# A change to a kernel

A Trainium2 kernel in raw Bass for eight cores. Each change is traced through the code before it is run; then its result is given, and at the end why.

## The inputs

From the reference program:

~~~python
D_MODEL = 1024
BATCH = 16
SEQ = 256
DEPTH = 2
DEC_BATCH = 2
DEC_SEQ = 1024
GRID_W = 64
N_RET_HEADS = 4
RET_DK = 128
RET_DV = 256
RET_CHUNK = 128
N_GMLP_GROUPS = 4
GMLP_CH = 128
GMLP_CHUNK = 128
RET_QK_W = N_RET_HEADS * RET_DK
RET_V_W = N_RET_HEADS * RET_DV
GMLP_W = N_GMLP_GROUPS * GMLP_CH
EVEN_IN_W = 2 * RET_QK_W + 2 * RET_V_W + 2 * GMLP_W
EVEN_OUT_W = RET_V_W + GMLP_W
CONV_CH = D_MODEL
CONV_K = 3
D_FF = 4 * D_MODEL
N_MOD = 6
EPS = 1e-6
def setup_inputs(seed: int = 0) -> dict:
    key = jax.random.key(seed)
    ks = jax.random.split(key, 32)
    nrm = lambda k, shape, s: jax.random.normal(k, shape, jnp.float32) * s
    d = D_MODEL
    inp = {}
    inp["x_prompt"] = nrm(ks[0], (BATCH, SEQ, d), 1.0)
    inp["x_sample"] = nrm(ks[1], (DEC_BATCH, DEC_SEQ, d), 1.0)
    inp["state_l0_ret"] = nrm(ks[2], (DEC_BATCH, 2, N_RET_HEADS, RET_DK, RET_DV), 0.5)
    inp["c"] = nrm(ks[3], (DEC_BATCH, d), 1.0)
    inp["c_ctx"] = nrm(ks[4], (d,), 1.0)
    inp["l0_norm1"] = 1.0 + nrm(ks[5], (d,), 0.1)
    inp["l0_w_in"] = nrm(ks[6], (d, EVEN_IN_W), d ** -0.5)
    inp["l0_ret_decay_exp"] = (5.0 + jnp.arange(N_RET_HEADS, dtype=jnp.float32))[None, :] + nrm(ks[7], (2, N_RET_HEADS), 0.1)
    inp["l0_gmlp_ws"] = nrm(ks[8], (N_GMLP_GROUPS, GMLP_CHUNK, GMLP_CHUNK), GMLP_CHUNK ** -0.5)
    inp["l0_gmlp_b"] = 1.0 + nrm(ks[9], (N_GMLP_GROUPS, GMLP_CHUNK), 0.1)
    inp["l0_w_out"] = nrm(ks[10], (EVEN_OUT_W, d), EVEN_OUT_W ** -0.5)
    inp["l0_norm2"] = 1.0 + nrm(ks[11], (d,), 0.1)
    inp["l0_w_mod"] = nrm(ks[12], (d, N_MOD * d), 0.5 * d ** -0.5)
    inp["l0_b_mod"] = nrm(ks[13], (N_MOD * d,), 0.02)
    inp["l0_ffn_w1"] = nrm(ks[14], (d, D_FF), d ** -0.5)
    inp["l0_ffn_w2"] = nrm(ks[15], (D_FF, d), D_FF ** -0.5)
    inp["l1_norm1"] = 1.0 + nrm(ks[16], (d,), 0.1)
    inp["l1_w_in"] = nrm(ks[17], (d, 3 * CONV_CH), d ** -0.5)
    inp["l1_conv_w"] = nrm(ks[18], (CONV_K, CONV_CH), CONV_K ** -0.5)
    inp["l1_w_out"] = nrm(ks[19], (CONV_CH, d), CONV_CH ** -0.5)
    inp["l1_norm2"] = 1.0 + nrm(ks[20], (d,), 0.1)
    inp["l1_w_mod"] = nrm(ks[21], (d, N_MOD * d), 0.5 * d ** -0.5)
    inp["l1_b_mod"] = nrm(ks[22], (N_MOD * d,), 0.02)
    inp["l1_ffn_w1"] = nrm(ks[23], (d, D_FF), d ** -0.5)
    inp["l1_ffn_w2"] = nrm(ks[24], (D_FF, d), D_FF ** -0.5)
    inp["final_norm"] = 1.0 + nrm(ks[25], (d,), 0.1)
    return inp
~~~

## The kernel

This version passes the check below. Parts that the changes do not touch are left out, as marked.

~~~python
import numpy as np
import concourse.bass as bass
import concourse.mybir as mybir
from concourse.bass_utils import run_bass_kernel_spmd
F32 = mybir.dt.float32
BF16 = mybir.dt.bfloat16
AF = mybir.ActivationFunctionType
OP = mybir.AluOpType
D = 1024
NT = 768
HW = 784
EPS = 1e-6
# ... lines 13 to 16 left out
GRPS = [(0, 512, 0), (512, 768, 1)]
SEGS = [(2, 256), (4, 64)]
# ... lines 19 to 25 left out
    def up(self, *key, by=1):
        self.n += by
        self.counts[(self.name,) + key] = self.n
        return self.h, by
    def at(self, *key):
        return self.h, self.counts.get((self.name,) + key, 1)
# ... lines 32 to 51 left out
def weight_stream():
# ... lines 53 to 59 left out
    for l in (0, 1):
        if l == 1:
            placed = 0
            for m in range(8):
                while placed < (3 * m + 2) // 4 + 1:
                    s.append(("in1", 1, placed))
                    placed += 1
                if m in MODS_IN1:
                    s.append(("mod",) + MODS_IN1[m])
            s += [("out1", 1, b) for b in range(2)]
        for b in range(8):
            s.append(("w1", l, b))
            if b in MODS_W1[l]:
                s.append(("mod",) + MODS_W1[l][b])
        for m in range(8):
            s.append(("w2", l, m))
            if l == 0 and m in MODS_W2:
                s.append(("mod",) + MODS_W2[m])
# ... lines 78 to 80 left out
    for key in BEHIND:
# ... lines 82 to 84 left out
def _build(nc, counts):
    def din(name, shape):
        return nc.dram_tensor(name, list(shape), F32, kind="ExternalInput").ap()
    xin = din("xin", [128, 8, NT])
# ... lines 89 to 107 left out
    W[("out1", 1)] = din("l1_w_out", [2, 128, 4096])
    y_out = nc.dram_tensor("y", [D, NT], F32, kind="ExternalOutput").ap()
    ns_out = nc.dram_tensor("ns", [2, 2, 4, 128, 256], F32, kind="ExternalOutput").ap()
    pos = {"at": (nc.sbuf_base + 63) // 64 * 64}
    def sb(name, shape, dt=F32):
        size = 4 if dt == F32 else 2
        for n in shape[1:]:
            size *= n
        t = nc.alloc_sbuf_tensor_at(name, list(shape), dt, offset=pos["at"])
        pos["at"] += (size + 31) // 32 * 32
        assert pos["at"] <= 229368, (name, pos["at"])
        return t
    xT = sb("xT", [128, 8, NT])
    hT = sb("hT", [128, 8, HW], BF16)
    ring = [sb(f"ring{i}", [128, 4096], BF16) for i in range(NSLOT)]
    ident = sb("ident", [128, 128])
    ones_bf = sb("ones_bf", [128, 128], BF16)
    vecAT = sb("vecAT", [128, 96])
    vecBT = sb("vecBT", [128, 80])
# ... lines 127 to 139 left out
    nsq = sb("nsq", [128, 2, NT], BF16)
    rstd = sb("rstd", [128, NT])
    wbias = [sb(f"wbias{i}", [128, 32, 2]) for i in range(3)]
    at_tq = pos["at"]
    tq = [sb(f"tq{i}", [128, NT]) for i in range(3)]
# ... lines 145 to 158 left out
    qT = sb("qT", [128, 4, NT], BF16)
    at_k = pos["at"]
    kT = sb("kT", [128, 4, NT], BF16)
# ... lines 162 to 165 left out
    uT = sb("uT", [128, 4, NT])
    zone = pos["at"]
    pos["at"] = at_u
    gmT = sb("gmT", [128, 4, 2 * NT], BF16)
    pos["at"] = at_k
    xr = sb("xr", [128, 8, NT])
# ... lines 172 to 188 left out
    onorm = sb("onorm", [128, 8, NT], BF16)
    pos["at"] = at_o
    zg = sb("zg", [128, 6, 512])
    sqR = sb("sqR", [128, 2, 2, 256], BF16)
    pos["at"] = zone + 32768
    Sfp = sb("Sfp", [128, 3, 2, 256])
    pos["at"] = base
    mixT = sb("mixT", [128, 8, NT], BF16)
    pos["at"] = at_qd
    gtmp = sb("gtmp", [128, 2, NT])
# ... lines 199 to 205 stand in the diff
    scB = sb("scB", [128, 2, D], BF16)
    prod = sb("prod", [128, 2, D], BF16)
    identb = sb("identb", [128, 128], BF16)
    macc = sb("macc", [128, 2, 4, 2])
    pos["at"] = base
    mix1T = sb("mix1T", [128, 8, NT], BF16)
    PS = [nc.alloc_psum_tensor(f"ps{i}", [128, 512], F32) for i in range(8)]
    mm = Sig(nc, "matmuls_done", counts)
    ac = Sig(nc, "activations_done", counts)
    ve = Sig(nc, "vector_done", counts)
    po = Sig(nc, "power_done", counts)
    slot = [Sig(nc, f"slot{i}_filled", counts) for i in range(NSLOT)]
    ld = {n: Sig(nc, f"{n}_loaded", counts) for n in
          ("ident", "vA", "vB", "tri", "qrow", "rde", "cols", "gws", "gb", "s0", "xo0", "xo1", "xo2") + tuple(f"x{k}" for k in range(8))}
# ... lines 220 to 225 left out
    for i, key in enumerate(stream):
# ... lines 227 to 241 left out
    def sp_program(sp):
        for k in range(0, 8, 2):
            sp.dma_start(out=xT[:, k:k + 2, :], in_=xin[:, k:k + 2, :]).then_inc(*ld[f"x{k}"].up(0, by=16))
        sp.dma_start(out=vecBT[:, :], in_=vecB[:, :]).then_inc(*ld["vB"].up(0, by=16))
# ... lines 246 to 250 left out
        sp.dma_start(out=ident[:, :], in_=ident_d[:, :]).then_inc(*ld["ident"].up(0, by=16))
# ... lines 252 to 261 left out
        for gi, (a, b_, c) in enumerate(GRPS):
# ... lines 263 to 268 left out
    def pool_program(pool):
# ... lines 270 to 286 left out
        for t in range(6):
# ... lines 288 to 291 left out
            pool.tensor_tensor(bst[:, r, 11:12], bst[:, r, 10:11], mhalf[:, 0:1], OP.pow).then_inc(*po.up("z_rstd", t))
        for i in range(15, NP):
            load(i)
    def pe_program(pe):
        readers = {b: [] for b in range(8)}
        def claim(b):
            for s in readers[b]:
                pe.wait_ge(*s)
            readers[b] = []
        def group(out, pairs):
            n = len(pairs)
            for i, (l, r) in enumerate(pairs):
                inst = pe.matmul(out, l, r, start=(i == 0), stop=(i == n - 1))
            return inst
        def transposes(items):
            for o, i_, n in items:
                inst = pe.transpose(o, i_, ident[0:n, 0:n])
            return inst
        def stats(n, k):
# ... lines 311 to 313 left out
            if k == first:
                claim(6)
                claim(7)
# ... lines 317 to 322 left out
        def modulation(l, which, half, b):
            key = ("mod", l, which, half)
            pe.wait_ge(*piece_ready(key))
            claim(b)
            w = piece(key)
            for j in range(4):
                inst = group(PS[b][:, 2 * j:2 * j + 2], [(w[:, k, j * 128:(j + 1) * 128], scT[:, k, :]) for k in range(8)])
            inst.then_inc(*mm.up("piece", key))
# ... lines 331 to 350 left out
        for half in range(2):
# ... lines 352 to 361 left out
            for k in range(4 * half, 4 * half + 4):
                pe.wait_ge(*ac.at("h", 0, k))
                pe.wait_ge(*ve.at("h", 0, k))
                for m in range(4):
                    wt = w[:, k, m * 128:(m + 1) * 128]
                    inst = pe.matmul(PS[4 + m // 2][:, m % 2 * 256:m % 2 * 256 + 256], wt, hT[:, k, 512:768], start=(k == 0 and m % 2 == 0),
                                     stop=(k == 7), skip_group_check=True)
                    if k == 7:
                        inst.then_inc(*mm.up("q", m, 1))
                    inst = pe.matmul(PS[m][:, :], wt, hT[:, k, 0:512], start=(k == 0), stop=(k == 7))
                    if k == 7:
                        inst.then_inc(*mm.up("q", m, 0))
# ... lines 374 to 377 left out
        def turned(m):
            b = 6 + m % 2
            claim(b)
            if m == 0:
                pe.wait_ge(*ld["ident"].at(0))
            pe.wait_ge(*ac.at("kf", m))
            for t in range(4):
                inst = pe.transpose(PS[b][:, t * 128:(t + 1) * 128], kf[:, m % 2, t * 128:(t + 1) * 128], ident[:, :])
            inst.then_inc(*mm.up("kt", m))
# ... lines 387 to 419 left out
        def other_kv(t):
# ... lines 421 to 429 left out
            for hv in range(2):
                if t == 0:
                    pe.wait_ge(*piece_ready(("in0", 0, IN0[f"v{hv}"])))
# ... lines 433 to 435 left out
        def other_states(t):
# ... lines 437 to 442 left out
            for h in range(4):
                pe.matmul(PS[4 + h][:, 0:256], kso[:, r, 0, h * 128:(h + 1) * 128], vo[:, r, h * 256:(h + 1) * 256],
                          start=(t == 0), stop=(t == 5), skip_group_check=True)
                inst = pe.matmul(PS[4 + h][:, 256:512], kso[:, r, 1, h * 128:(h + 1) * 128], vo[:, r, h * 256:(h + 1) * 256],
                                 start=False, stop=(t == 5), skip_group_check=True)
                if t == 5:
                    inst.then_inc(*mm.up("So", 5, h))
            if t < 5:
                inst.then_inc(*mm.up("So", t))
# ... lines 452 to 459 left out
        def v_group(i):
            t, hv = 2 * (i // 4) + i % 2, i // 2 % 2
# ... lines 462 to 464 left out
        def scores(j):
# ... lines 466 to 470 left out
            for jt in range(2):
                inst = pe.matmul(PS[4][:, jt * 256:(jt + 1) * 256], kT[:, h, s * 256 + jt * 128:s * 256 + (jt + 1) * 128],
                                 qT[:, h, s * 256:(s + 1) * 256], start=True, stop=True)
            inst.then_inc(*mm.up("scores", j))
            readers[4] = [ve.at("PT", j)]
        def out_T(j):
# ... lines 477 to 486 left out
            for et in range(2):
# ... lines 488 to 492 left out
                inst = group(PS[b][:, et * 256:(et + 1) * 256], terms)
            inst.then_inc(*mm.up("o", j))
            readers[b] = [ve.at("onorm", j)]
        def final_state(j):
# ... lines 497 to 499 left out
            for d in range(2):
                inst = group(PS[b][:, d * 256:(d + 1) * 256], [(ksc[:, 2 * s + jt, d, h * 128:(h + 1) * 128],
                                                                v_tok[:, 2 * s + jt, h * 256:(h + 1) * 256]) for jt in range(2)])
            inst.then_inc(*mm.up("S_final", j))
# ... lines 504 to 514 left out
        def spatial(t):
# ... lines 516 to 520 left out
            for g in range(4):
                inst = pe.matmul(PS[b][:, g * 128:(g + 1) * 128], zn[:, t, g * 128:(g + 1) * 128], wsT[:, g, :], start=True, stop=True)
            inst.then_inc(*mm.up("sv", t))
# ... lines 524 to 548 left out
        def g_unit(m, between=None):
# ... lines 550 to 553 left out
            for gi in (1, 0):
                a, b_, c = GRPS[gi]
                b = gbank[("g", m)][gi]
                claim(b)
# ... lines 558 to 578 left out
        def chunk(key, gi, w, m, rhs, width, ks, first, last):
            b = pbank[key] + gi
            if first:
                claim(b)
            for k in ks:
                inst = pe.matmul(PS[b][:, 0:width], w[:, k, m * 128:(m + 1) * 128], rhs(k), start=(first and k == ks[0]),
                                 stop=(last and k == ks[-1]))
            if last:
                inst.then_inc(*mm.up(*key, gi))
# ... lines 588 to 591 left out
        nA, nB = (lambda k: mix1T[:, k, 0:512]), (lambda k: mix1T[:, k, 512:768])
# ... lines 593 to 595 left out
        def mod_behind(table, at):
            if at in table and table[at][:2] not in MOD_ROWS:
                key = ("mod",) + table[at]
                modulation(*table[at], pbank[key])
        def conditions(c):
            b = pbank[("cond", c)]
            if c == 0:
                pe.wait_ge(*ve.at("identb"))
            for k in range(8):
                if k % 4 == 0:
                    claim(b + k // 4)
                inst = pe.matmul(PS[b + k // 4][:, k % 4 * 128:(k % 4 + 1) * 128], scT[:, k, c:c + 1].broadcast_to([128, 128]), identb[:, :],
                                 start=True, stop=True)
            inst.then_inc(*mm.up("cond_row", c))
            for h in range(2):
                readers[b + h] = [ve.at("cond_row", c)]
        def freed(key, *what):
            for gi in range(2):
                readers[pbank[key] + gi] = [s(gi) for s in what]
# ... lines 615 to 629 left out
        for mg in range(2):
# ... lines 631 to 633 left out
        for mg in range(2):
            chunk(("out0", mg), 1, w, mg, mB, 256, order[11:], False, True)
            chunk(("out0", mg), 0, w, mg, mA, 512, order[11:], False, True)
        for mg in range(8):
# ... lines 638 to 644 left out
            freed(key, lambda gi: ve.at("x", 1, mg, gi))
# ... lines 646 to 652 left out
        def mlp_up(l, n):
# ... lines 654 to 656 left out
            for m in range(32):
# ... lines 658 to 663 left out
                freed(key, lambda gi: ve.at("t", l, m, gi))
# ... lines 665 to 667 left out
        for mg in range(8):
# ... lines 669 to 674 left out
                chunk(key, 0, w, 0, aA, 512, list(range(28)), True, False)
                pe.wait_ge(*ac.at("a", 0, 31))
                chunk(key, 1, w, 0, aB, 256, list(range(28, 32)), False, True)
                chunk(key, 0, w, 0, aA, 512, list(range(28, 32)), False, True)
            else:
                chunk(key, 1, w, 0, aB, 256, list(range(32)), True, True)
                chunk(key, 0, w, 0, aA, 512, list(range(32)), True, True)
            freed(key, lambda gi: ve.at("x", 2, mg, gi))
            mm.mark("piece", key)
# ... lines 684 to 705 stand in the diff
        for m in range(8):
            for j, part in enumerate(("cg", "hv", "bg")):
                key = (part, m)
                u = 3 * m + j
                pk = ("in1", 1, u // 4)
                if u >= 2:
# ... lines 712 to 722 stand in the diff
        pe.wait_ge(*ve.at("mix1", 6, 0))
# ... lines 724 to 731 stand in the diff
            chunk(("out1", mg), 0, w, mg, nA, 512, [7], False, True)
        for mg in range(8):
            key = ("out1", mg)
            pk = ("out1", 1, mg // 4)
            if mg == 4:
                pe.wait_ge(*piece_ready(pk))
            if mg >= 2:
                chunk(key, 1, piece(pk), mg % 4, nB, 256, list(range(8)), True, True)
                chunk(key, 0, piece(pk), mg % 4, nA, 512, list(range(8)), True, True)
            freed(key, lambda gi: ve.at("x", 3, mg, gi))
# ... lines 742 to 746 left out
        def last_stats(gi, k):
            a, b_, c = GRPS[gi]
# ... lines 749 to 751 left out
            if k == 5:
                claim(b)
            pe.wait_ge(*(ve if k == 5 else ac).at("nsq", 4, k, gi))
            pe.matmul(PS[b][:, 0:b_ - a], ones_bf[:, :], nsq[:, k % 2, a:b_], start=(k == 5), stop=(k == 7)).then_inc(*mm.up("ss", 4, k, gi))
        def last_part(gi, mg, ks):
            pk = ("w2", 1, mg)
            b = (8 * gi + mg) % 6
            if ks[0] == 0:
                claim(b)
# ... lines 761 to 763 left out
            a, b_, c = GRPS[gi]
            for k in ks:
                inst = pe.matmul(PS[b][:, 0:b_ - a], w[:, k, :], aT[:, k, a:b_], start=(k == 0), stop=(k == 31))
            if ks[-1] == 31:
                inst.then_inc(*mm.up("w2", 1, mg, gi))
# ... lines 769 to 775 left out
        for gi in range(2):
            for mg in range(8):
# ... lines 778 to 781 left out
                elif gi == 1:
# ... lines 783 to 785 left out
    def act_program(act):
        act.wait_ge(*ld["vB"].at(0))
        for c in range(2):
            act.activation(scT[:, :, c], vecBT[:, 40 + 8 * c:48 + 8 * c], AF.Silu).then_inc(*ac.up("cond"))
# ... lines 790 to 798 left out
        def inv_rms(n, gi, *ss):
            a, b_, c = GRPS[gi]
            act.wait_ge(*mm.at("ss", n, 7, *ss))
            act.activation(rstd[:, a:b_], PS[6 + gi][:, 0:b_ - a], AF.Ln, scale=1.0 / D, bias=EPS).then_inc(*ac.up("ln", n, gi))
            act.wait_ge(*ac.at("ln", n, gi))
            act.activation(rstd[:, a:b_], rstd[:, a:b_], AF.Exp, scale=-0.5).then_inc(*ac.up("rstd", n, gi))
# ... lines 805 to 811 left out
        act.activation(lgB[:, :], rdeT[:, :], AF.Exp, scale=-float(np.log(2.0))).then_inc(*ac.up("g0"))
        act.wait_ge(*ac.at("g0"))
        act.activation(lgB[:, :], lgB[:, :], AF.Ln, scale=-1.0, bias=1.0).then_inc(*ac.up("lg"))
        act.wait_ge(*ac.at("lg"))
        for d in range(2):
            ds = slice(4 * d, 4 * d + 4)
            act.activation(c0B[:, ds], lgB[:, ds], AF.Exp, scale=colsT[:, 4 + d:5 + d]).then_inc(*ac.up("c0B"))
            for jt in range(2):
                act.activation(kd[:, jt, ds], lgB[:, ds], AF.Exp, scale=colsT[:, 2 * d + jt:2 * d + jt + 1]).then_inc(*ac.up("kd"))
            for t in range(6):
                act.activation(kdo[:, t, ds], lgB[:, ds], AF.Exp, scale=colsT[:, 6 + 2 * t + d:7 + 2 * t + d]).then_inc(*ac.up("kdo"))
        def h_out(half):
            act.wait_ge(*ve.at("Amod", 0, 0, half))
            act.wait_ge(*ve.at("mod", 0, 0, half))
            for k in range(4 * half, 4 * half + 4):
                act.wait_ge(*ve.at("xr", k))
                act.activation(hT[:, k, 0:512], xr[:, k, 0:512], AF.Identity, scale=Amod[:, 0, k, 0:1],
                               bias=mod[0][:, k, 0:1]).then_inc(*ac.up("h", 0, k))
        h_out(0)
        act.wait_ge(*ve.at("tri"))
        for h in range(4):
            if h > 0:
                act.wait_ge(*ve.at("mask", h - 1))
            for d in range(2):
                act.activation(dec[:, d, :], tp[:, d, :], AF.Exp, scale=lgB[:, 4 * d + h:4 * d + h + 1]).then_inc(*ac.up("decay", h, d))
        h_out(1)
        act.wait_ge(*ld["qrow"].at(0))
        for d in range(2):
            for h in range(4):
                act.activation(qdec[:, d, h, :], qrow[:, d, :], AF.Exp, scale=lgB[:, 4 * d + h:4 * d + h + 1]).then_inc(*ac.up("qdec"))
        for m in range(4):
            act.wait_ge(*mm.at("q", m, 0))
            act.activation(qT[:, m, 0:512], PS[m][:, :], AF.Copy).then_inc(*ac.up("qT", m))
        def k_out(m):
            b = 2 * (m % 3)
            act.wait_ge(*mm.at("k", m, 1))
            act.activation(kT[:, m, 512:768], PS[b + 1][:, 0:256], AF.Copy).then_inc(*ac.up("kTB", m))
# ... lines 849 to 854 left out
            act.activation(kf[:, m % 2, :], PS[b][:, :], AF.Copy).then_inc(*ac.up("kf", m))
        def k_turned(m):
            act.wait_ge(*mm.at("kt", m))
            src = PS[6 + m % 2][:, :].rearrange("p (s j n) -> p j s n", s=2, j=2)
            for jt in range(2):
                act.activation(ksc[:, :, 1, m * 128:(m + 1) * 128].rearrange("p (s j) n -> p j s n", j=2)[:, jt], src[:, jt], AF.Copy,
                               scale=kd[:, jt, 4 + m:5 + m]).then_inc(*ac.up("ksc", m))
# ... lines 862 to 866 left out
        def other_rms(b, bk):
# ... lines 868 to 871 left out
            act.activation(ro, PS[bk][:, 0:256], AF.Ln, scale=1.0 / D, bias=EPS).then_inc(*ac.up("oln", b))
            act.wait_ge(*ac.at("oln", b))
            act.activation(ro, ro, AF.Exp, scale=-0.5).then_inc(*ac.up("ors", b))
        def other_h(b):
# ... lines 876 to 878 left out
            for k in range(4):
                act.activation(hoN[:, b % 2, k, :], xo[:, b, k, :], AF.Identity, scale=Amod[:, 0, k, 1:2],
                               bias=mod[0][:, k, 1:2]).then_inc(*ac.up("ho", b))
        def u_out(m):
            act.wait_ge(*mm.at("u", m, 0))
            act.activation(uT[:, m, 0:512], PS[2 * ((m + 1) % 3)][:, :], AF.Copy).then_inc(*ac.up("u", m))
# ... lines 885 to 903 left out
        for t in range(6):
            for hv in range(2):
                act.wait_ge(*mm.at("vo", t, hv))
                if t >= 2 and hv == 0:
                    act.wait_ge(*mm.at("So", t - 2))
                if t == 0 and hv == 0:
                    act.wait_ge(*mm.at("kt", 3))
                act.activation(vo[:, t % 2, hv * 512:(hv + 1) * 512], PS[obank[("vo", t, hv)]][:, :], AF.Copy).then_inc(*ac.up("vo", t, hv))
# ... lines 912 to 925 left out
        def z_norm(t):
# ... lines 927 to 929 left out
            act.activation(zn[:, t, :], zg[:, t, :], AF.Identity, scale=bst[:, t, 11:12], bias=bst[:, t, 12:13]).then_inc(*ac.up("zn", t))
# ... lines 931 to 937 left out
        def v_out(t):
            act.wait_ge(*mm.at("v", t, 0))
            act.activation(v_tok[:, t, 0:512], PS[vbank[("v", 4 * (t // 2) + t % 2)]][:, :], AF.Copy).then_inc(*ac.up("v", t))
        def state_out(j):
# ... lines 942 to 946 left out
            act.activation(Sfp[:, j % 3, :, :], PS[vbank[("St", j)]][:, :].rearrange("p (d e) -> p d e", d=2), AF.Copy
# ... lines 948 to 954 left out
        def o_rms(j):
# ... lines 956 to 959 left out
            act.activation(ro, PS[7][:, j % 2 * 256:(j % 2 + 1) * 256], AF.Ln, scale=4.0 / 256.0, bias=4.0 * EPS).then_inc(*ac.up("rln", j))
            act.wait_ge(*ac.at("rln", j))
            act.activation(ro, ro, AF.Exp, scale=-0.5).then_inc(*ac.up("ror", j))
        for i in range(12):
            if i % 4 < 2:
                v_out(2 * (i // 4) + i % 4)
            if i in (2, 3):
                t = i - 2
                act.wait_ge(*mm.at("v", t, 1))
                act.activation(v_tok[:, t, 512:1024], PS[vbank[("v", i)]][:, :], AF.Copy).then_inc(*ac.up("v1", t))
# ... lines 970 to 979 left out
        def g_out(m):
            if m >= 2:
                act.wait_ge(*ve.at("mix", m - 2))
            for gi in (1, 0):
                a, b_, c = GRPS[gi]
                act.wait_ge(*mm.at("g", m, gi))
                act.activation(gtmp[:, m % 2, a:b_], PS[gbank[("g", m)][gi]][:, 0:b_ - a], AF.Tanh, scale=0.5).then_inc(*ac.up("tanh", m, gi))
# ... lines 987 to 989 left out
        def resid(n, l, ni):
            for mg in range(8):
# ... lines 992 to 997 left out
                for gi in (1, 0):
                    a, b_, c = GRPS[gi]
                    act.activation(hT[:, mg, a:b_], xT[:, mg, a:b_], AF.Copy, scale=Amod[:, l * 2 + ni, mg, c:c + 1]
# ... lines 1001 to 1005 left out
        def mlp_up(l):
            for m in range(32):
                for gi in (1, 0):
                    a, b_, c = GRPS[gi]
                    act.wait_ge(*ve.at("t", l, m, gi))
                    act.activation(rl[:, m % 2, a:b_], tq[m % 3][:, a:b_], AF.Relu, bias=wbias[2 * l][:, m, c:c + 1]
                                   ).then_inc(*ac.up("relu", l, m, gi))
                act.wait_ge(*ac.at("relu", l, m, 0))
                act.activation(aT[:, m, :], rl[:, m % 2, :], AF.Square).then_inc(*ac.up("a", l, m))
        resid(1, 0, 1)
        wait_phase(act, "gate", ve, mm)
        for j in (5, 6, 7):
# ... lines 1018 to 1031 stand in the diff
            a, b_, c = GRPS[gi]
            for mg in range(8):
                act.wait_ge(*ve.at("x", 4, mg, gi))
                if mg < 6:
                    if mg >= 2:
                        act.wait_ge(*ve.at("sqsum", 4, max(mg - 2, 1), gi))
                    act.activation(tq[mg % 2][:, a:b_], xT[:, mg, a:b_], AF.Square).then_inc(*ac.up("nsq", 4, mg, gi))
                else:
                    if mg == 7:
# ... lines 1041 to 1045 left out
    def dve_program(dve):
# ... lines 1047 to 1049 left out
        for d, sign in ((0, 1.0), (1, -1.0)):
            dve.tensor_scalar(tp[:, d, :], triT[:, :], sign, 0.0, OP.mult, OP.max).then_inc(*ve.up("tri"))
        dve.tensor_scalar(ip[:, 0, :], triT[:, :], 0.0, SDK, OP.is_ge, OP.mult).then_inc(*ve.up("ind"))
        dve.tensor_scalar(ip[:, 1, :], triT[:, :], 0.0, SDK, OP.is_le, OP.mult).then_inc(*ve.up("ind"))
        def modulation(l, which, half, b):
            j0 = which * 8 + half * 4
            dve.wait_ge(*mm.at("piece", ("mod", l, which, half)))
            for c in range(2):
                dve.tensor_tensor(mod[l][:, j0:j0 + 4, c], PS[b][:, 0:8].rearrange("p (j c) -> p j c", c=2)[:, :, c],
                                  vecAT[:, l * 48 + j0:l * 48 + j0 + 4], OP.add).then_inc(*ve.up("mod", l, which, half))
            scales(l, which, half)
        done = []
        def mod_rows(l, which, half, steps):
# ... lines 1063 to 1068 left out
            for i in steps:
# ... lines 1070 to 1072 left out
                elif done:
                    dve.wait_ge(*ve.at("mod_step", done[-1], 6 + i))
                dve.scalar_tensor_tensor(prod[:, c, :], w[:, j, :], 1.0, scB[:, c, :], OP.mult, OP.mult, accum_out=macc[:, r, j, c:c + 1]
                                         ).then_inc(*ve.up("mod_step", key, i))
            if steps[-1] == 7:
                done.append(key)
                ve.mark("piece", key)
                dve.wait_ge(*ve.at("piece", key))
                for c in range(2):
                    dve.tensor_tensor(mod[l][:, j0:j0 + 4, c], macc[:, r, :, c], vecAT[:, l * 48 + j0:l * 48 + j0 + 4], OP.add
                                      ).then_inc(*ve.up("mod", l, which, half))
                scales(l, which, half)
        def scales(l, which, half):
            j0 = which * 8 + half * 4
            if which in (1, 4):
                ni = 0 if which == 1 else 1
                dve.wait_ge(*ve.at("mod", l, which, half))
                for c in range(2):
                    dve.scalar_tensor_tensor(Amod[:, l * 2 + ni, 4 * half:4 * half + 4, c], mod[l][:, j0:j0 + 4, c], 1.0,
                                             vecBT[:, (l * 2 + ni) * 8 + 4 * half:(l * 2 + ni) * 8 + 4 * half + 4], OP.add, OP.mult
                                             ).then_inc(*ve.up("Amod", l, ni, half))
        def mod_behind(table, at):
            if at in table and table[at][:2] not in MOD_ROWS:
                modulation(*table[at], pbank[("mod",) + table[at]])
        def conditions(c):
            b = pbank[("cond", c)]
# ... lines 1099 to 1103 left out
        def x_rms(ks):
            for k in ks:
                dve.wait_ge(*ld[f"x{k // 2 * 2}"].at(0))
                dve.tensor_tensor(xr[:, k, :], xT[:, k, :], rstd[:, :], OP.mult).then_inc(*ve.up("xr", k))
        def h_out(half):
# ... lines 1109 to 1113 left out
            for k in range(4 * half, 4 * half + 4):
                dve.tensor_scalar(hT[:, k, 512:768], xr[:, k, 512:768], Amod[:, 0, k, 1:2], mod[0][:, k, 1:2], OP.mult, OP.add
                                  ).then_inc(*ve.up("h", 0, k))
        for gi in range(2):
# ... lines 1118 to 1122 left out
        dve.tensor_scalar(kdo[:, :, :], kdo[:, :, :], SDK, None, OP.mult).then_inc(*ve.up("kdo"))
        dve.tensor_scalar(kd[:, :, :], kd[:, :, :], SDK, None, OP.mult).then_inc(*ve.up("kd"))
        dve.wait_ge(*ve.at("ind"))
        for h in range(4):
            dve.wait_ge(*ac.at("decay", h, 1))
            dve.tensor_tensor(dec[:, :, :], dec[:, :, :], ip[:, :, :], OP.mult).then_inc(*ve.up("half", h))
            dve.wait_ge(*ve.at("half", h))
            for jt, x0 in ((0, 128), (1, 0)):
                dve.tensor_tensor(Mm[:, h, jt, :], dec[:, 0, x0:x0 + 256], dec[:, 1, x0:x0 + 256], OP.add).then_inc(*ve.up("mask", h))
        h_out(1)
        dve.wait_ge(*ac.at("qdec"))
        for m in range(4):
# ... lines 1135 to 1137 left out
            for d in range(2):
                dve.tensor_tensor(qdT[:, d, m, :], src, qdec[:, d, m, :], OP.mult).then_inc(*ve.up("qdT", m))
# ... lines 1140 to 1142 left out
        def k_turned(m):
            dve.wait_ge(*ac.at("ksc", m))
            src = PS[6 + m % 2][:, :].rearrange("p (s j n) -> p j s n", s=2, j=2)
            for jt in range(2):
                dve.tensor_scalar(ksc[:, :, 0, m * 128:(m + 1) * 128].rearrange("p (s j) n -> p j s n", j=2)[:, jt], src[:, jt],
                                  kd[:, jt, m:m + 1], None, OP.mult).then_inc(*ve.up("ksc", m))
        def other_norm(b):
            ro = rstd[:, b * 256:(b + 1) * 256]
            dve.wait_ge(*ac.at("ors", b))
            for half in range(2):
                ks = slice(4 * half, 4 * half + 4)
                dve.tensor_tensor(xo[:, b, ks, :], xo[:, b, ks, :], ro.unsqueeze(1).broadcast_to([128, 4, 256]), OP.mult
# ... lines 1155 to 1158 left out
            for k in range(4, 8):
                dve.tensor_scalar(hoN[:, b % 2, k, :], xo[:, b, k, :], Amod[:, 0, k, 1:2], mod[0][:, k, 1:2], OP.mult, OP.add
# ... lines 1161 to 1164 left out
        def other_k(t):
# ... lines 1166 to 1168 left out
            for d in range(2):
                dve.tensor_tensor(kso[:, t % 2, d, :].rearrange("p (h n) -> p h n", h=4),
                                  PS[obank[("ko", t)]][:, :].rearrange("p (h n) -> p h n", h=4),
                                  kdo[:, t, 4 * d:4 * d + 4].unsqueeze(2).broadcast_to([128, 4, 128]), OP.mult).then_inc(*ve.up("kso", t))
# ... lines 1173 to 1186 left out
        for t in range(6):
# ... lines 1188 to 1190 left out
            if t == 3:
                dve.wait_ge(*ld["s0"].at(0))
                for j in range(8):
                    dve.tensor_scalar(SinF[:, j, :], SinF[:, j, :], c0B[:, j:j + 1], None, OP.mult).then_inc(*ve.up("SinF0"))
        def z_stats(t):
# ... lines 1196 to 1200 left out
            dve.tensor_scalar(bst[:, t, 10:11], bst[:, t, 9:10], EPS, None, OP.add).then_inc(*ve.up("z_var", t))
        def z_shift(t):
            dve.wait_ge(*po.at("z_rstd", t))
            dve.scalar_tensor_tensor(bst[:, t, 12:13], bst[:, t, 8:9], -1.0, bst[:, t, 11:12], OP.mult, OP.mult).then_inc(*ve.up("z_shift", t))
        def gm_out(t):
# ... lines 1206 to 1210 left out
            dve.tensor_tensor(ps, ps, gbB[:, :, :], OP.add).then_inc(*ve.up("gmt", t))
            dve.wait_ge(*ve.at("gmt", t))
            dve.tensor_tensor(gmT[:, :, t * 128:(t + 1) * 128], ps, uT[:, :, t * 128:(t + 1) * 128], OP.mult).then_inc(*ve.up("gm", t))
# ... lines 1214 to 1216 left out
        def Sin(h):
            dve.wait_ge(*mm.at("So", 5, h))
            dve.tensor_tensor(Sin4[:, :, h, :], SinF4[:, :, h, :], PS[4 + h][:, :].rearrange("p (d e) -> p d e", d=2), OP.add
# ... lines 1220 to 1238 left out
        def mask(j):
# ... lines 1240 to 1242 left out
            dve.tensor_tensor(PT[:, j % 6, :, :], PS[4][:, :].rearrange("p (j n) -> p j n", j=2), Mm[:, j % 4, :, :], OP.mult
                              ).then_inc(*ve.up("PT", j))
        def o_out(j):
# ... lines 1246 to 1248 left out
            dve.tensor_tensor(onorm[:, 2 * h:2 * h + 2, s * 256:(s + 1) * 256], PS[(3, 5, 6)[j % 3]][:, :].rearrange("p (e n) -> p e n", e=2),
                              ro.unsqueeze(1).broadcast_to([128, 2, 256]), OP.mult).then_inc(*ve.up("onorm", j))
# ... lines 1251 to 1262 left out
        def gate(m):
            for gi in (1, 0):
                a, b_, c = GRPS[gi]
                dve.wait_ge(*ac.at("tanh", m, gi))
                dve.scalar_tensor_tensor(gtmp[:, m % 2, a:b_], gtmp[:, m % 2, a:b_], 1.0, PS[gbank[("g", m)][gi]][:, 0:b_ - a], OP.add, OP.mult
                                         ).then_inc(*ve.up("gate", m, gi))
            dve.wait_ge(*ve.at("gate", m, 0))
            dve.tensor_tensor(mixT[:, m, :], gtmp[:, m % 2, :], onorm[:, m, :], OP.mult).then_inc(*ve.up("mix", m))
# ... lines 1271 to 1275 left out
        def add_square(n, k, a, b_, *gi):
# ... lines 1277 to 1279 left out
            if k == 1:
                dve.tensor_tensor(tq[2][:, a:b_], tq[0][:, a:b_], tq[1][:, a:b_], OP.add).then_inc(*ve.up("sqsum", n, k, *gi))
                return
            dve.wait_ge(*ve.at("sqsum", n, k - 1, *gi))
            if k < 5:
                dve.tensor_tensor(tq[2][:, a:b_], tq[2][:, a:b_], tq[k % 2][:, a:b_], OP.add).then_inc(*ve.up("sqsum", n, k, *gi))
            else:
                dve.tensor_tensor(nsq[:, 1, a:b_], tq[2][:, a:b_], tq[1][:, a:b_], OP.add).then_inc(*ve.up("nsq", n, k, *gi))
        def resid(n, l, which, key, table, sh_l, sh_which):
            if n == 1:
                dve.tensor_copy(identb[:, :], ident[:, :]).then_inc(*ve.up("identb"))
# ... lines 1291 to 1293 left out
            for mg in range(8):
                for gi in (1, 0):
                    a, b_, c = GRPS[gi]
# ... lines 1297 to 1299 left out
                    dve.scalar_tensor_tensor(xT[:, mg, a:b_], PS[pbank[key + (mg,)] + gi][:, 0:b_ - a],
                                             mod[l][:, which * 8 + mg, c:c + 1], xT[:, mg, a:b_], OP.mult, OP.add
                                             ).then_inc(*ve.up("x", n, mg, gi))
                add_square(n, mg - 1, 0, NT)
# ... lines 1304 to 1311 left out
                    mod_rows(1, 1, 1, range(6))
                if n == 2 and mg == 1:
                    mod_rows(1, 1, 1, range(6, 8))
                    mod_rows(1, 0, 0, range(4))
                if n == 2 and mg == 2:
                    mod_rows(1, 0, 0, range(4, 8))
                    mod_rows(1, 0, 1, range(2))
                if n == 2 and mg == 3:
                    mod_rows(1, 0, 1, range(2, 8))
# ... lines 1321 to 1335 stand in the diff
        def mlp_up(l, n):
            for m in range(32):
                if m >= 3:
                    dve.wait_ge(*ac.at("relu", l, m - 3, 0))
                scaled(n, ("w1", l, m), tq[m % 3], wbias[2 * l][:, m, :], "t", l, m)
                if m == 0:
                    dve.wait_ge(*ve.at("cond_row", 1))
                if m % 2 == 1:
                    mod_rows(l, 5, m // 16, [m // 2 % 8])
        resid(1, 0, 2, ("out0",), MODS_OUT0, 0, 3)
# ... lines 1346 to 1357 stand in the diff
            scaled(2, ("cg", m), tq[m % 2], wbias[1][:, 3 * m, :], "cg", m)
            if m > 0:
# ... lines 1360 to 1366 stand in the diff
                dve.wait_ge(*ac.at("c", m, gi))
                dve.scalar_tensor_tensor(xc[:, m % 2, a:b_], tq[2][:, a:b_], wbias[1][:, 3 * m + 1, c:c + 1], cS[:, m % 2, a:b_],
                                         OP.add, OP.mult).then_inc(*ve.up("xc", m, gi))
            scaled(2, ("bg", m), tb[:, m % 2, :], wbias[1][:, 3 * m + 2, :], "bg", m)
            mod_behind(MODS_IN1, m)
        mixed(7)
        resid(3, 1, 2, ("out1",), {}, 1, 3)
        mlp_up(1, 3)
        def norm_out(k, gi):
            a, b_, c = GRPS[gi]
# ... lines 1377 to 1379 left out
            dve.scalar_tensor_tensor(xT[:, k, a:b_], xT[:, k, a:b_], vecBT[:, 32 + k:33 + k], rstd[:, a:b_], OP.mult, OP.mult
                                     ).then_inc(*ve.up("y", k, gi))
        for gi in range(2):
            a, b_, c = GRPS[gi]
            for mg in range(8):
# ... lines 1385 to 1387 left out
                dve.scalar_tensor_tensor(xT[:, mg, a:b_], PS[(8 * gi + mg) % 6][:, 0:b_ - a], mod[1][:, 40 + mg, c:c + 1],
                                         xT[:, mg, a:b_], OP.mult, OP.add).then_inc(*ve.up("x", 4, mg, gi))
# ... lines 1390 to 1395 left out
    obank, vbank, gbank, pbank = {}, {}, {}, {}
    turns = []
    for t in range(6):
        turns += [("ko", t), ("vo", t, 0), ("vo", t, 1)]
        if t == 2:
            turns.append(("osum", 2))
    for i, key in enumerate(turns):
        obank[key] = i % 4
    turns = [("z", t) for t in range(6)]
    for i in range(12):
        turns.append(("v", i))
        if 3 <= i < 11:
            turns.append(("St", i - 3))
    for i, key in enumerate(turns):
        vbank[key] = i % 3
    turns = []
    for m in range(8):
        turns.append(("g", m))
        if m in MODS_GATE:
            turns.append(("mod",) + MODS_GATE[m])
    for i, key in enumerate(turns):
        gbank[key] = ((0, 1), (2, 4), (5, 3), (6, 7))[i % 4]
    pairs = []
    for mg in range(8):
        pairs.append(("out0", mg))
        if mg in MODS_OUT0:
            pairs.append(("mod",) + MODS_OUT0[mg])
        if mg in (5, 6):
            pairs.append(("cond", mg - 5))
    for l in (0, 1):
# ... lines 1426 to 1437 stand in the diff
            for mg in range(8):
                pairs.append(("w2", 0, mg))
                if mg in MODS_W2 and MODS_W2[mg][:2] not in MOD_ROWS:
                    pairs.append(("mod",) + MODS_W2[mg])
    for i, key in enumerate(pairs):
        pbank[key] = 2 * (i % 3)
    sp_program(nc.sync)
    pool_program(nc.gpsimd)
    pe_program(nc.tensor)
# ... lines 1447 to 1452 left out
def kernel(**inp):
# ... lines 1454 to 1459 left out
    ident = np.eye(128, dtype=np.float32)
# ... lines 1461 to 1467 left out
    shared = {
        "vecA": vecA, "tri": tri, "qrow": qrow, "gb": gb, "rde": rde, "ident_d": ident,
# ... lines 1470 to 1486 left out
    for core in range(8):
# ... lines 1488 to 1511 left out
        m.update({"xin": np.ascontiguousarray(xin.T.reshape(8, 128, NT).transpose(1, 0, 2)),
# ... lines 1513 to 1515 left out
        in_maps.append(m)
# ... lines 1517 to 1520 left out
    for core in range(8):
# ... lines 1522 to 1529 left out
~~~

## The check

Each version is built for the chip and then run in the instruction-level simulator with its race detector on. The run must end, and the outputs must be finite and agree with the reference within bounds. A version can fail by a data race, a semaphore race, a deadlock, NaN or inf, wrong values, a read of memory that it has not written, or a refusal by the build. The simulator fills memory that was never written with NaN and refuses most reads of bytes that still belong to an earlier tile. The race detector takes semaphore waits and drains, with what follows from them, as order. Queue order serves between TensorE's matmuls and transposes, except in the row-tile case below; on another engine it does not order a compute instruction's write after an earlier compute instruction's read, whatever the distance. It also counts as data races, when nothing orders them, two engines on one PSUM bank and 32-partition quadrant, reads included; two matmuls from different row tiles of one tiling mode into one bank and quadrant; and two Pool instructions in which different Q7 cores both read or both write the same 16 partitions, the cores being counted from each operand's start partition. A wait on an engine's compute instruction covers its earlier compute instructions. Most reads of SBUF or PSUM bytes last written under another tensor's name are refused, padding included.

## Change 1, to the kernel above

~~~diff
--- before.py
+++ after.py
@@ -199,7 +199,7 @@
     pos["at"] = base
     aT = sb("aT", [128, 32, NT], BF16)
     rl = sb("rl", [128, 2, NT])
-    dg = sb("dg", [128, 24, 128], BF16)
+    taps = sb("taps", [128, 2, NT])
     cS = sb("cS", [128, 2, NT])
     xc = sb("xc", [128, 2, NT], BF16)
     tb = sb("tb", [128, 2, NT])
@@ -684,22 +684,6 @@
             if mg > 1:
                 stats(2, mg - 2)
             mod_behind(MODS_W2, mg)
-        def conv(m):
-            r = m % 2
-            pe.wait_ge(*ve.at("xc", m, 0))
-            for gi in (1, 0):
-                a, b_, c = GRPS[gi]
-                b = pbank[("conv", m)] + gi
-                nseg, n = SEGS[gi]
-                claim(b)
-                pe.matmul(PS[b][:, 0:b_ - a], dg[:, 8 + m, :], xc[:, r, a:b_], start=True, stop=False)
-                for s in range(nseg):
-                    o0 = s * n
-                    pe.matmul(PS[b][:, o0 + 1:o0 + n], dg[:, m, :], xc[:, r, a + o0:a + o0 + n - 1], start=False, stop=False)
-                    inst = pe.matmul(PS[b][:, o0:o0 + n - 1], dg[:, 16 + m, :], xc[:, r, a + o0 + 1:a + o0 + n], start=False,
-                                     stop=(s == nseg - 1))
-                inst.then_inc(*mm.up("conv", m, gi))
-            freed(("conv", m), lambda gi: ve.at("mix1", m, gi))
         pe.wait_ge(*piece_ready(("in1", 1, 0)))
         w = piece(("in1", 1, 0))
         first_two(2, [("cg", 0), ("hv", 0)], [w, w], [0, 1])
@@ -712,11 +696,9 @@
                     if u % 4 == 0:
                         pe.wait_ge(*piece_ready(pk))
                     from_h(key, piece(pk), u % 4, list(range(8)), True, True)
-                freed(key, lambda gi: ve.at(part, m, gi))
+                freed(key, lambda gi: ve.at(part, m, gi), lambda gi: ac.at("bias", part, m))
                 if u % 4 == 3:
                     mm.mark("piece", pk)
-                if j == 0 and m > 0:
-                    conv(m - 1)
             mod_behind(MODS_IN1, m)
         pe.wait_ge(*piece_ready(("out1", 1, 0)))
         w = piece(("out1", 1, 0))
@@ -724,8 +706,6 @@
         for mg in range(2):
             chunk(("out1", mg), 1, w, mg, nB, 256, list(range(7)), True, False)
             chunk(("out1", mg), 0, w, mg, nA, 512, list(range(7)), True, False)
-            if mg == 0:
-                conv(7)
         pe.wait_ge(*ve.at("mix1", 7, 0))
         for mg in range(2):
             chunk(("out1", mg), 1, w, mg, nB, 256, [7], False, True)
@@ -1018,14 +998,27 @@
             act.wait_ge(*st_ns[j % 3].at(j))
         mlp_up(0)
         resid(2, 1, 0)
+        def column_bias(m, j, part):
+            act.wait_ge(*mm.at(part, m, 1))
+            act.activation(wbias[1][:, 3 * m + j, :], PS[pbank[(part, m)] + 1][:, 256:258], AF.Copy).then_inc(*ac.up("bias", part, m))
         for m in range(8):
+            column_bias(m, 0, "cg")
             if m >= 2:
                 act.wait_ge(*ve.at("xc", m - 2, 0))
+            act.wait_ge(*ac.at("bias", "cg", m))
             for gi in (1, 0):
                 a, b_, c = GRPS[gi]
                 act.wait_ge(*ve.at("cg", m, gi))
                 act.activation(cS[:, m % 2, a:b_], tq[m % 2][:, a:b_], AF.Identity, bias=wbias[1][:, 3 * m, c:c + 1]
                                ).then_inc(*ac.up("c", m, gi))
+            column_bias(m, 1, "hv")
+            column_bias(m, 2, "bg")
+            if m >= 2:
+                act.wait_ge(*ve.at("mix1", m - 2, 0))
+            for gi in (1, 0):
+                a, b_, c = GRPS[gi]
+                act.wait_ge(*ve.at("xc", m, gi))
+                act.activation(taps[:, m % 2, a:b_], xc[:, m % 2, a:b_], AF.Copy, scale=vecBT[:, 64 + m:65 + m]).then_inc(*ac.up("mid", m, gi))
         resid(3, 1, 1)
         mlp_up(1)
         for gi in range(2):
@@ -1321,15 +1314,12 @@
                 if mg == 6:
                     dve.wait_ge(*ve.at("mod", sh_l, sh_which, 1))
                     dve.tensor_copy(hT[:, :, 768:770], mod[sh_l][:, sh_which * 8:sh_which * 8 + 8, :]).then_inc(*ve.up("sh", n))
-                if n == 2:
-                    for j in range(3 * mg, 3 * mg + 3):
-                        dve.tensor_scalar(dg[:, j, :], ident[:, :], vecBT[:, 56 + j:57 + j], None, OP.mult).then_inc(*ve.up("dg"))
         def scaled(n, key, out, bias, *sig):
             for gi in (1, 0):
                 a, b_, c = GRPS[gi]
                 b = pbank[key] + gi
                 dve.wait_ge(*mm.at(*key, gi))
-                if gi == 1:
+                if gi == 1 and n != 2:
                     dve.tensor_copy(bias, PS[b][:, 256:258]).then_inc(*ve.up("bias", *sig))
                 dve.wait_ge(*ac.at("rstd", n, gi))
                 dve.tensor_tensor(out[:, a:b_], PS[b][:, 0:b_ - a], rstd[:, a:b_], OP.mult).then_inc(*ve.up(*sig, gi))
@@ -1346,12 +1336,30 @@
         mlp_up(0, 1)
         resid(2, 0, 5, ("w2", 0), MODS_W2, 1, 0)
         def mixed(m):
+            r = m % 2
             for gi in (1, 0):
                 a, b_, c = GRPS[gi]
-                dve.wait_ge(*mm.at("conv", m, gi))
+                nseg, n = SEGS[gi]
+                x3 = xc[:, r, a:b_].rearrange("p (s n) -> p s n", s=nseg)
+                t3 = taps[:, r, a:b_].rearrange("p (s n) -> p s n", s=nseg)
+                dve.wait_ge(*ac.at("mid", m, gi))
+                dve.scalar_tensor_tensor(t3[:, :, 1:n], x3[:, :, 0:n - 1], vecBT[:, 56 + m:57 + m], t3[:, :, 1:n], OP.mult, OP.add
+                                         ).then_inc(*ve.up("left", m, gi))
+            for gi in (1, 0):
+                a, b_, c = GRPS[gi]
+                nseg, n = SEGS[gi]
+                x3 = xc[:, r, a:b_].rearrange("p (s n) -> p s n", s=nseg)
+                t3 = taps[:, r, a:b_].rearrange("p (s n) -> p s n", s=nseg)
+                dve.wait_ge(*ve.at("left", m, gi))
+                dve.scalar_tensor_tensor(t3[:, :, 0:n - 1], x3[:, :, 1:n], vecBT[:, 72 + m:73 + m], t3[:, :, 0:n - 1], OP.mult, OP.add
+                                         ).then_inc(*ve.up("right", m, gi))
+            dve.wait_ge(*ac.at("bias", "bg", m))
+            for gi in (1, 0):
+                a, b_, c = GRPS[gi]
+                dve.wait_ge(*ve.at("right", m, gi))
                 dve.wait_ge(*ve.at("bg", m, gi))
-                dve.scalar_tensor_tensor(mix1T[:, m, a:b_], tb[:, m % 2, a:b_], wbias[1][:, 3 * m + 2, c:c + 1],
-                                         PS[pbank[("conv", m)] + gi][:, 0:b_ - a], OP.add, OP.mult).then_inc(*ve.up("mix1", m, gi))
+                dve.scalar_tensor_tensor(mix1T[:, m, a:b_], tb[:, r, a:b_], wbias[1][:, 3 * m + 2, c:c + 1], taps[:, r, a:b_], OP.add, OP.mult
+                                         ).then_inc(*ve.up("mix1", m, gi))
         for m in range(8):
             if m >= 2:
                 dve.wait_ge(*ac.at("c", m - 2, 0))
@@ -1360,7 +1368,8 @@
                 mixed(m - 1)
             scaled(2, ("hv", m), tq[2], wbias[1][:, 3 * m + 1, :], "hv", m)
             if m >= 2:
-                dve.wait_ge(*mm.at("conv", m - 2, 0))
+                dve.wait_ge(*ac.at("mid", m - 2, 0))
+            dve.wait_ge(*ac.at("bias", "hv", m))
             for gi in (1, 0):
                 a, b_, c = GRPS[gi]
                 dve.wait_ge(*ve.at("hv", m, gi))
@@ -1426,12 +1435,10 @@
         if l == 1:
             for m in range(8):
                 pairs.append(("cg", m))
-                if m > 0:
-                    pairs.append(("conv", m - 1))
                 pairs += [("hv", m), ("bg", m)]
                 if m in MODS_IN1:
                     pairs.append(("mod",) + MODS_IN1[m])
-            pairs += [("out1", 0), ("conv", 7)] + [("out1", mg) for mg in range(1, 8)]
+            pairs += [("out1", mg) for mg in range(8)]
         for m in range(32):
             pairs.append(("w1", l, m))
         if l == 0:
~~~

### Trace

1. The diff, in order.
 - Layout: `dg` [128,24,128] BF16 becomes `taps` [128,2,NT] F32.
 - PE: `conv` is removed, both its calls are dropped, and `freed(key, ...)` for cg/hv/bg gains `ac.at("bias", part, m)`.
 - ACT: new `column_bias` reads PSUM columns 256:258 of bank `pbank+1` into `wbias[1]`. A new `mid` activation writes `taps`.
 - DVE: the `dg` builds go. `scaled` skips the bias copy for n == 2. `mixed` is rewritten as left/right/mix on `taps`. The xc wait moves from `conv` to `mid`, with a new wait on `bias hv`.
 - Bank table: the `conv` pairs are removed, and `out1` pairs run 0 to 7.

2. Space. `dg` took 24*128*2 = 6144 bytes per partition. `taps` takes 2*768*4 = 6144. `cS`, `xc` and `tb` keep their offsets.

3. Tap meaning. Old `dg[:, j]` was `ident * vecBT[:, 56+j]`, with j = m for the left neighbour, 8+m for the middle and 16+m for the right. The new columns are 56+m, 64+m and 72+m. The middle is `taps = xc * vecBT[:, 64+m]`. Left adds x3[0:n-1] into t3[1:n], and right adds x3[1:n] into t3[0:n-1]. For gi=0 `SEGS` gives 2 x 256 = 512, and for gi=1 4 x 64 = 256. The old ranges o0+1..o0+n and o0..o0+n-1 match, and the largest column, 79, lies within 80.

4. Who writes `taps` first? At m=0 ACT waits `ve.at("xc", 0, gi)` and writes [:, 0, 512:768] and then [:, 0, 0:512]. DVE `left` waits `ac.at("mid", 0, gi)`. Each part of the row is written under its own name before it is read, so no unwritten bytes are met.

5. Reuse of `taps` and `xc`. At m=2 ACT waits `ve.at("mix1", 0, 0)`, and gi=0 is the last increment of `mix1` 0, so row 0 of `taps` is free. Row 0 of `xc` is rewritten by DVE at m=2. Its readers are `mid` 0 (waited as `ac.at("mid", m - 2, 0)`) and left/right 0. `mixed(0)` ran at m=1 and waited `ve.at("right", 0, gi)` for both gi, which also covers left. Those reads are complete before the write. `right` waits `left` for each gi, so the in-place update is ordered.

6. Does the wait graph close a cycle? ACT at trip m runs: bias cg, wait xc m-2, c, bias hv, bias bg, wait mix1 m-2, wait xc m, mid.
 DVE at trip m runs: scaled cg, mixed(m-1), scaled hv, xc, scaled bg.
 At m=0, `mid` 0 needs xc 0, which needs hv 0 and `bias hv` 0, both earlier. `bias bg` 0 needs PE's bg 0. At m=1, mixed(0) needs `mid` 0 and bg 0, both earlier. At m=7, mixed(7) after the loop needs `mid` 7, which needs xc 7, issued inside the loop.
 PE's claims wait for a DVE signal and a bias of a group about three pairs back, such as bg m-1 for bg m, when no modulation shifts the rotation. ACT reaches that bias without needing the new group. PE's wait on mix1 (6,0) is met at DVE's m=7. No cycle appears.

7. Bias values. `wbias[1][:, 3m+j, :]` is now written by ACT. ACT waits `bias cg` before `c`. DVE waits `bias hv` before xc and `bias bg` before mix1. Each reader is ordered. n is 2 only for cg/hv/bg, since `mlp_up` passes 1 or 3, so the up-projection keeps its own bias copy.

8. The PSUM read itself. `column_bias(m, j, part)` waits only `mm.at(part, m, 1)` and then reads `PS[pbank[(part, m)] + 1][:, 256:258]`. `scaled(2, (part, m), ...)` at gi=1 computes b = `pbank[key] + 1`, waits `mm.at(part, m, 1)` and `ac.at("rstd", 2, 1)`, and reads `PS[b][:, 0:256]`. Both touch the same bank over all four quadrants, on ScalarE and VectorE. Is there an order between them?

9. Take m=0, cg. If its pair is 2p, the bank is 2p+1 for both. ACT's instruction waits on PE's cg increment. DVE's waits on the same increment and on `rstd`, which ACT issued in `resid(2, 1, 0)`, before `column_bias`. That wait therefore covers nothing of the bias read. ACT waits `ve.at("cg", 0, gi)` only after the bias activation, and DVE has no wait on `bias cg` at all. Neither access comes after the other, so both may run at the same time.

10. Middle trip m=3, hv. ACT reaches `column_bias(3, 1, "hv")` after `c` 3, which waits `ve.at("cg", 3, 0)`. DVE's `scaled` for hv 3 follows mixed(2). Its waits concern `mid` 2, `left` 2, `right` 2, `bg` 2 and `bias bg` 2, all before this read. The wait `ac.at("bias", "hv", 3)` stands after `scaled`, so it orders xc and not the tensor_tensor on the bank. For bg 7 ACT's read waits only `mm.at("bg", 7, 1)`, while `scaled` for bg 7 comes before mixed(7)'s wait on `bias bg`. These pairs are open too.

11. Do disjoint columns help? No. The Trainium skill's PSUM page reports that ScalarE-read with VectorE-read on one bank and quadrant raises a collision even for disjoint columns, and says to guard by bank x quadrant. The old bias copy ran on DVE, the same engine as the multiply, so there was one reader engine.

12. PE reuse of the banks. The new `freed` lists both `ve.at(part, m, gi)` and `ac.at("bias", part, m)`, so PE's later writes come after both readers. This side is closed. Only the ACT/DVE pair is open.

13. Weighing. Shapes, values, space and the wait graph hold on the printed lines. The unordered ScalarE and VectorE reads of one bank begin at cg 0 in layer 1 and recur for 24 groups. The lack of a wait holds on every schedule, so the forecast is a data race by PSUM bank conflict.

Verdict before the run: it fails with a data race (chance of passing: 4 in 100).

### Result

The version failed with a data race.

~~~text
PsumBankConflict: PSUM bank conflict (core 0): Activation READ(ps1) and the earlier DVE READ(ps1) both use PSUM bank 1, partitions 0-31, and nothing orders them: the earlier instruction is DVE instruction #431 and engine Activation is only synchronized with DVE instructions through #430.
Prior Instruction I-7369 : DVE TensorTensor out=[dt.float32@tq0_75_set+512:[[768, 128], [1, 256]]] in=[dt.float32@ps1_set:[[512, 128], [1, 256]], dt.float32@rstd_71_set+512:[[768, 128], [1, 256]]] op=AluOpType.mult  update:S[vector_done]++1
Current Instruction I-6054 : ACT Activation out=[dt.float32@wbias1_73_set:[[64, 128], [1, 2]]] in=[dt.float32@ps1_set+256:[[512, 128], [1, 2]], 0, 1, 0] func=ActivationFunctionType.Copy  update:S[activations_done]++1
~~~

## Trying a fix

Steps 8 to 10 found this. DVE #431 is the `cg` 0 multiply on `ps1`, columns 0 to 255; Activation reads columns 256:258, covered only through #430. Both wait for PE alone. One wait inside `scaled` orders all 24 groups.

~~~diff
--- before.py
+++ after.py
@@ -1320,4 +1320,6 @@
                 b = pbank[key] + gi
                 dve.wait_ge(*mm.at(*key, gi))
+                if gi == 1 and n == 2:
+                    dve.wait_ge(*ac.at("bias", *key))
                 if gi == 1 and n != 2:
                     dve.tensor_copy(bias, PS[b][:, 256:258]).then_inc(*ve.up("bias", *sig))
~~~

The multiply now follows the bias read of its bank, while `freed` holds PE's next write behind both. The risk is a cycle. Activation needs xc m-1 and mix1 m-3 before bias cg m, and cg m before bias hv and bg m; DVE issues each earlier. No count or space changes. The wait also covers the reuse of `tq[2]` and `tb`. A fault that the first one hid remains possible, but none shows in the printed lines. Chance of passing: 90 in 100.

The patched version passed the check.

The pass confirms that the added wait closes the race and makes no cycle. The patch cures the fault and gives up the overlap of the two reads of each group. The waits on `bias hv` and `bias bg` after `scaled` are now redundant. "Both wait for PE alone" is false: the multiply also waits `ac.at("rstd", n, gi)`, which orders nothing after the bias read. The patched version was not run on a chip.

## Why change 1 failed

The deciding rule stands in the check: two engines on one PSUM bank and quadrant need an order, reads included. The Trainium skill's PSUM page measured such reads, started together, as a collision even at disjoint columns, with mostly wrong data for the readers. Before the change DVE's own `tensor_copy` took the bias, so one engine did both reads.

The trace in hindsight. Steps 8 to 10 decided it and hold. Step 9 picked the very pair that the message names. The message answers the question that ends step 8.

Recounted: 24 × 128 × 2 and 2 × 768 × 4 are both 6144 bytes; the largest tap column is 79 of 80; 8 × 3 gives 24 groups.

Step 9's "issued in `resid(2, 1, 0)`" rests on left-out lines, though `c` at m = 0 needs that `rstd` and only `column_bias` stands between. Step 6's freedom from deadlock was not settled by the failing run. The patched version, which keeps every wait of the change and adds one, ran to the end and so bears it out.

To carry over. When a change puts two accesses of one PSUM bank and quadrant on different engines, reads included, check that semaphore waits, directly or through a chain, put one after the other: a shared wait on the producer orders neither, and disjoint columns do not help.
